# A change to a kernel

A Trainium2 kernel in Tile for eight cores. Each change is traced through the code before it is run; then its result is given, and at the end why.

## The inputs

From the reference program:

~~~python
D_MODEL = 1024
BATCH = 1
SEQ = 2048
DEPTH = 1
N_Q_HEADS = 8
N_KV_HEADS = 2
HEAD_DIM = 64
ATTN_WIDTH = N_Q_HEADS * HEAD_DIM
KV_WIDTH = N_KV_HEADS * HEAD_DIM
Q_BLOCK = 128
ROPE_THETA = 10000.0
ROPE_AXIS_DIM = HEAD_DIM // 2
GRID_W = 64
SSM_WIDTH = D_MODEL // 2
SSM_GROUP = 16
SSM_GROUPS = SSM_WIDTH // SSM_GROUP
SSM_STATE = 64
N_DIRS = 2
DT_MIN = 1e-3
DT_MAX = 1e-1
LAMBDA_RE_MAX = -1e-4
MIX_WIDTH = ATTN_WIDTH + SSM_WIDTH
IN_WIDTH = ATTN_WIDTH + 2 * KV_WIDTH + SSM_WIDTH
FFN_HIDDEN = -(-8 * D_MODEL // (3 * 256)) * 256
N_MOD = 6
NORM_EPS = 1e-6
kernel_name = "hymba_style_gqa_s5_bidir_encoder"
_first_inputs = setup_float32
_narrow_inputs = setup_float32
~~~

The reference program's inputs, by name, type and shape, before any split over the cores:

~~~text
x: bfloat16 [1, 2048, 1024]
c: bfloat16 [1, 1024]
w_ada: bfloat16 [1, 1024, 6144]
b_ada: bfloat16 [1, 6144]
norm1: bfloat16 [1, 1024]
w_in: bfloat16 [1, 1024, 1280]
q_norm: bfloat16 [1, 64]
k_norm: bfloat16 [1, 64]
ssm_lam_re: bfloat16 [1, 2, 32, 64]
ssm_lam_im: bfloat16 [1, 2, 32, 64]
ssm_log_dt: bfloat16 [1, 2, 32]
ssm_b_re: bfloat16 [1, 2, 32, 64, 16]
ssm_b_im: bfloat16 [1, 2, 32, 64, 16]
ssm_c_re: bfloat16 [1, 2, 32, 16, 64]
ssm_c_im: bfloat16 [1, 2, 32, 16, 64]
ssm_d: bfloat16 [1, 512]
w_glu: bfloat16 [1, 512, 512]
b_glu: bfloat16 [1, 512]
attn_out_norm: bfloat16 [1, 512]
ssm_out_norm: bfloat16 [1, 512]
w_out: bfloat16 [1, 1024, 1024]
norm2: bfloat16 [1, 1024]
w_ffn_in: bfloat16 [1, 1024, 5632]
w_ffn_out: bfloat16 [1, 2816, 1024]
final_norm: bfloat16 [1024]
~~~

## The kernel

This version passes the check below. Parts that the changes do not touch are left out, as marked.

~~~python
import math
import numpy as np
from concourse import mybir, bass
from concourse.masks import make_identity
from concourse.libnrt import PhysicalAddress
from concourse.replica_groups import get_cc_xor_peer_info
ACT = mybir.ActivationFunctionType
ALU = mybir.AluOpType
AX = mybir.AxisListType
BF = mybir.dt.bfloat16
F16 = mybir.dt.float16
F32 = mybir.dt.float32
I32 = mybir.dt.int32
EIGHT = ("core_a", "core_b", "hbm")
GROUPS = [list(range(8))]
EPS = 1e-6
MAGIC = 12582912.0
TWO_PI = 6.283185
T = 16
def input_shard_spec():
    return {
        "x": (None, EIGHT, None),
        "c": (None, EIGHT),
        "w_ada": (None, EIGHT, None),
        "ssm_lam_re": (None, None, EIGHT, None),
        "ssm_lam_im": (None, None, EIGHT, None),
        "ssm_log_dt": (None, None, EIGHT),
        "ssm_b_re": (None, None, EIGHT, None, None),
        "ssm_b_im": (None, None, EIGHT, None, None),
        "ssm_c_re": (None, None, EIGHT, None, None),
        "ssm_c_im": (None, None, EIGHT, None, None),
        "ssm_d": (None, EIGHT),
    }
def _tables():
    rows = np.repeat(np.arange(32, dtype=np.float64), 64)
    cols = np.tile(np.arange(64, dtype=np.float64), 32)
    inv = 1.0 / (10000.0 ** (np.arange(0, 32, 2, dtype=np.float64) / 32))
    ang = np.concatenate([rows[:, None] * inv, cols[:, None] * inv], axis=-1)
    rope = np.concatenate([np.cos(ang), np.sin(ang)], axis=-1).astype(np.float32)
    i = np.arange(17, dtype=np.float32)
    j = np.arange(128, dtype=np.float32)
    ex = np.concatenate([i, 16 - i, j, 127 - j])
    cst = np.tile(ex, (128, 1)).astype(np.float16)
    return rope, cst
def kernel(tc, ins, outs):
    from contextlib import ExitStack
    with ExitStack() as st:
        _body(tc, ins, outs, st)
def _body(tc, ins, outs, st):
    from contextlib import ExitStack
    nc = tc.nc
    V, S, G, PE, SY = nc.vector, nc.scalar, nc.gpsimd, nc.tensor, nc.sync
    ET = mybir.EngineType
    st.enter_context(nc.allow_non_contiguous_dma(reason="small parameter layouts"))
    pool = st.enter_context(tc.sbuf_pool(name="main", bufs=1))
    rot = st.enter_context(tc.sbuf_pool(name="rot", bufs=2))
    ring = st.enter_context(tc.sbuf_pool(name="ring", bufs=8))
    dpool = st.enter_context(tc.tile_pool(name="dr", bufs=1, space=bass.MemoryType.DRAM))
    psA = st.enter_context(tc.psum_pool(name="psA", bufs=3))
    psB = st.enter_context(tc.psum_pool(name="psB", bufs=2))
    psC = st.enter_context(tc.psum_pool(name="psC", bufs=2))
    psO = st.enter_context(tc.psum_pool(name="psO", bufs=1))
    st.enter_context(tc.manual_schedule(engines={ET.PE, ET.Activation, ET.DVE, ET.SP, ET.Pool}))
    def tl(shape, dt, name, tag=None):
        return pool.tile(shape, dt, name=name, tag=tag or name)
    def tA(shape, dt=F32, name="pa"):
        return psA.tile(shape, dt, name=name, tag="A")
    def tB(shape, dt=F32, name="pb"):
        return psB.tile(shape, dt, name=name, tag="B")
    def tC(shape, dt=F32, name="pc"):
        return psC.tile(shape, dt, name=name, tag="C")
    def tO(shape, dt=F32, name="po"):
        return psO.tile(shape, dt, name=name, tag="O")
    def rtile(shape, name):
        return ring.tile(shape, BF, name=name, tag="ring")
    def after(inst, prod, why):
        tc.add_manual_dep(inst.ins, prod.ins.name,
                          mybir.DependencyInfo(mybir.DependencyClass.Sync, mybir.DependencyReason.DATA), reason=why)
    rope_np, cst_np = _tables()
    rope_d = nc.inline_tensor(rope_np)
# ... lines 81 to 91 left out
    S.dma_start(out=c_t[:], in_=ins["c"].rearrange("a p -> p a"))
# ... lines 93 to 101 left out
    def win_k(k):
        return win[k // 2][:, k % 2, :]
    LM = tl([16, 128], BF, "LM")
    VR = tl([80, 128], BF, "VR")
    vec_rows = {"b_ada": 0, "norm1": 48, "norm2": 56, "final_norm": 64, "attn_out_norm": 72, "ssm_out_norm": 76}
    def vload(eng, nm, n):
        src = ins[nm]
        src = src.rearrange("(r p) -> r p", p=128) if len(src.shape) == 1 else src.rearrange("a (r p) -> (a r) p", p=128)
        eng.dma_start(out=VR[vec_rows[nm]:vec_rows[nm] + n, :], in_=src)
    for i, nm in enumerate(("ssm_lam_re", "ssm_lam_im")):
        S.dma_start(out=LM[8 * i:8 * i + 8, 0:64], in_=ins[nm][0].rearrange("d g p -> (d g) p"))
    ldt = tl([128, 8], BF, "ldt")
    G.dma_start(out=ldt[:], in_=ins["ssm_log_dt"][0].rearrange("d g -> (d g)").partition_broadcast(128))
    vload(G, "b_ada", 48)
    vload(S, "norm1", 8)
    cst = tl([128, 290], F16, "cst")
    G.dma_start(out=cst[:], in_=cst_d[:, :])
    gq = tl([128, 2, 64], BF, "gq")
    G.dma_start(out=gq[:, 0, :], in_=ins["q_norm"][0].partition_broadcast(128))
    G.dma_start(out=gq[:, 1, :], in_=ins["k_norm"][0].partition_broadcast(128))
    vload(SY, "norm2", 8)
    vload(SY, "final_norm", 8)
    vload(SY, "attn_out_norm", 4)
    vload(SY, "ssm_out_norm", 4)
    idh = tl([128, 128], F16, "idh")
    idf = tl([128, 128], F32, "idf")
    onesf = tl([128, 128], F32, "onesf")
# ... lines 129 to 136 left out
    KQ = tl([128, 2, 2048], F16, "KQ")
# ... lines 138 to 154 left out
    def warm(n, alloc=None):
        p = (alloc or tB)([128, 512], F32, "p_warm")
        for _ in range(n):
            PE.matmul(p[:].rearrange("p (a b) -> p a b", a=4), idb[:], idb[:].unsqueeze(1).to_broadcast([128, 4, 128]), start=True, stop=True)
    def rstd_of(dst, src, n):
        S.activation(dst, src, ACT.Ln, bias=epst[:], scale=1.0 / n)
        S.activation(dst, dst, ACT.Exp, scale=-0.5)
    SW = tl([128, 128], BF, "SW")
    stg = [tl([128, 2, 128], F16, f"stg{i}") for i in range(2)]
    mhalf = tl([128, 2], F32, "mhalf")
    cf = tl([128, 4], F32, "cf")
    chl = tl([128, 2], BF, "chl")
    S.activation(cf[:, 0:1], c_t[:], ACT.Exp, scale=-1.0)
    V.tensor_scalar(cf[:, 1:2], cf[:, 0:1], 1.0, None, op0=ALU.add)
    V.reciprocal(cf[:, 1:2], cf[:, 1:2])
# ... lines 170 to 174 left out
    rs = tl([128, 2], F32, "rs")
    xn = tl([128, 2, 1024], F16, "xn", "t4a")
    S.activation(junk[:, 0, :], xt[:, 0, :], ACT.Square, accum_out=ss[:, 0:1])
    dt = tl([128, 8], F32, "dt")
    S.activation(dt[:], ldt[:], ACT.Exp)
    rstd_of(rs[:, 0:1], ss[:, 0:1], 1024)
    V.tensor_copy(LM[:, 64:128], LM[:, 0:64])
    plm = tA([128, 16], BF, "p_lm")
    PE.transpose(plm[:], LM[:], idb[:16, :16])
    expo = cst[:, 0:34].rearrange("p (d i) -> p d i", d=2)
    jj = cst[:, 34:290].rearrange("p (d i) -> p d i", d=2)
    LV = tl([128, 16], F32, "LV")
    lr, li = LV[:, 0:8], LV[:, 8:16]
    V.tensor_scalar(lr, plm[:, 0:8], -1e-4, None, op0=ALU.min)
    V.tensor_copy(li, plm[:, 8:16])
    VT = tl([128, 80], F32, "VT")
    def vec(nm, i=0, n=1):
        r = vec_rows[nm] + i
        return VT[:, r:r + n]
    def mod_mm(w, n, name):
        ps = tC([128, n, 2], F32, "ps_" + name)
        for i in range(n):
            PE.matmul(ps[:, i, :], w[:, i * 128:(i + 1) * 128], chl[:], start=(i == 0), stop=(i == n - 1))
        return ps
    def mod_red(ps, n, name):
        part = tl([128, n], F32, "part_" + name)
        return part, V.tensor_reduce(part[:], ps[:], axis=AX.X, op=ALU.add)
    def mod_fin(allp, n, b0, name):
        m = tl([128, n], F32, "mod_" + name)
        V.tensor_reduce(m[:], allp[:].rearrange("p r f -> p f r"), axis=AX.X, op=ALU.add)
        V.tensor_tensor(m[:], m[:], vec("b_ada", b0, n), op=ALU.add)
        return m
    psm1 = mod_mm(ada1, 16, "m1")
    xd = tl([128, 8], F32, "xd")
    thr = tl([128, 8], F32, "thr")
# ... lines 210 to 222 left out
    V.tensor_tensor(thr[:], thr[:], tmp8[:], op=ALU.subtract)
    V.tensor_scalar(thr[:], thr[:], -0.5, 0.5, op0=ALU.max, op1=ALU.min)
    V.tensor_scalar(xn[:, 0, :], xt[:, 0, :], rs[:, 0:1], None, op0=ALU.mult)
    def outer(eng, dst, a8, e, n):
        for d in range(2):
            g4 = slice(d * 4, d * 4 + 4)
            eng.tensor_tensor(dst[:, g4], a8[:, g4].unsqueeze(2).to_broadcast([128, 4, n]),
                              e[:, d, :].unsqueeze(1).to_broadcast([128, 4, n]), op=ALU.mult)
# ... lines 231 to 236 left out
    MG = tl([128, 8, 128], F32, "MG", "W")
# ... lines 238 to 240 left out
    outer(G, angk, thr[:], expo, 17)
    hT = tl([128, 8, 256], F16, "hT", "t4b")
    pxn = [tA([128, 3, 256], F16, "p_xn"), tA([128, 2, 256], F16, "p_xn"), tC([128, 3, 256], F16, "p_xn")]
    pxk = [pxn[(kk >= 3) + (kk >= 5)][:, kk - (0, 3, 5)[(kk >= 3) + (kk >= 5)], :] for kk in range(8)]
    def x_tr(t):
        for kk in range(8):
            PE.transpose(pxk[kk][:, t * 128:(t + 1) * 128], xn[:, t, kk * 128:(kk + 1) * 128], idh[:])
# ... lines 248 to 250 left out
    x_tr(0)
    S.activation(mg[:], xk[:], ACT.Exp)
    V.tensor_scalar(xn[:, 1, :], xt[:, 1, :], rs[:, 1:2], None, op0=ALU.mult)
    V.tensor_scalar(rrk[:], angk[:], MAGIC, MAGIC, op0=ALU.add, op1=ALU.subtract)
# ... lines 255 to 257 left out
    for d, ix in ((0, 16), (1, 0)):
        V.tensor_copy(t16[:, d * 4:d * 4 + 4], rrk[:, d * 4:d * 4 + 4, ix])
    V.scalar_tensor_tensor(angk[:], rrk[:], -1.0, rrk[:], op0=ALU.mult, op1=ALU.max)
    V.tensor_copy(VT[:], pt[:])
    snk = tl([128, 8, 17], F32, "sink")
    cok = tl([128, 8, 17], F32, "cosk")
    snj = tl([128, 8, 128], F16, "sinj")
    coj = tl([128, 8, 128], F16, "cosj")
    S.activation(snk[:], rrk[:], ACT.Sin, scale=TWO_PI)
    m1 = mod_fin(all1, 16, 0, "m1")
    s1 = tl([128, 8], F32, "s1")
    V.scalar_tensor_tensor(s1[:], m1[:, 8:16], 1.0, vec("norm1", 0, 8), op0=ALU.add, op1=ALU.mult)
    for kk in range(8):
        p = pxk[kk]
        if kk < 5:
            V.tensor_scalar(hT[:, kk, :], p, s1[:, kk:kk + 1], m1[:, kk:kk + 1], op0=ALU.mult, op1=ALU.add)
        else:
            S.activation(hT[:, kk, :], p, ACT.Identity, scale=s1[:, kk:kk + 1], bias=m1[:, kk:kk + 1])
    S.activation(cok[:], angk[:], ACT.Sin, scale=-TWO_PI, bias=hpi[:])
    S.preload_act_table_set("natural_log_exp_and_others")
    for i in range(1, 4):
        d = SY.dma_start(out=win[i][:, :, 0:768], in_=w_in_v[:, 2 * i:2 * i + 2, 0:768])
        if i == 1:
            after(d, red1, "weights behind the first exchange")
    for i in range(4):
        SY.dma_start(out=win[i][:, :, 768:1280], in_=w_in_v[:, 2 * i:2 * i + 2, 768:1280])
    E1 = tl([128, 8, 16], BF, "E1")
    E2 = tl([128, 8, 16], BF, "E2")
    br_v = ins["ssm_b_re"][0].rearrange("d g p c -> p (d g) c")
    bi_v = ins["ssm_b_im"][0].rearrange("d g p c -> p (d g) c")
    SY.dma_start(out=E1[0:64], in_=br_v)
    SY.dma_start(out=E1[64:128], in_=bi_v)
    SY.dma_start(out=E2[0:64], in_=bi_v)
    SY.dma_start(out=E2[64:128], in_=br_v)
    CC = tl([128, 192], BF, "CC")
    cr_v = ins["ssm_c_re"][0].rearrange("d g c p -> (d g c) p")
    ci_v = ins["ssm_c_im"][0].rearrange("d g c p -> (d g c) p")
    SY.dma_start(out=CC[:, 0:64], in_=cr_v)
    SY.dma_start(out=CC[:, 64:128], in_=ci_v)
    SY.dma_start(out=CC[:, 128:192], in_=cr_v)
    dsk = tl([16, 4], BF, "dsk")
    SY.dma_start(out=dsk[:], in_=ins["ssm_d"][0].rearrange("(g c) -> c g", c=16))
    ada2 = rtile([128, 4096], "ada2")
    SY.dma_start(out=ada2[:], in_=ins["w_ada"][0][:, 2048:6144])
    bglu = tl([128, 512], BF, "bglu")
    SY.dma_start(out=bglu[:], in_=ins["b_glu"][0].partition_broadcast(128))
    wglu = rtile([128, 4, 512], "wglu")
    SY.dma_start(out=wglu[:], in_=ins["w_glu"][0].rearrange("(k p) n -> p k n", p=128))
    gqs = tl([128, 2, 64], F32, "gqs")
    G.tensor_scalar(gqs[:, 0, :], gq[:, 0, :], 0.125, None, op0=ALU.mult)
    G.tensor_copy(gqs[:, 1, :], gq[:, 1, :])
    TAB = tl([128, 2, 2, 2, 2, 32], F16, "TAB")
    TA, TB = TAB[:, 0], TAB[:, 1]
    def rope_tab(t, a):
        for tab, cso in ((TB, 32), (TA, 0)):
            ge = gqs[:, a, :].rearrange("p (i e) -> p e i", e=2)
            G.tensor_tensor(tab[:, t, a], ge, cs[:, t, cso:cso + 32].unsqueeze(1).to_broadcast([128, 2, 32]), op=ALU.mult)
    def rope_mul(dst, src, tab, t, a, b):
        for c, x, y in ((0, 0, 8), (1, 8, 10)):
            if a <= x and y <= b:
                V.tensor_tensor(dst[:, x:y], src[:, x:y], tab[:, t, c].unsqueeze(1).to_broadcast([128, y - x, 2, 32]), op=ALU.mult)
    for t in range(2):
        for a in range(2):
            rope_tab(t, a)
    outer(G, angj, t16[:], jj, 128)
    G.tensor_copy(SW[:, 0:64], idb[:, 64:128])
    G.tensor_copy(SW[:, 64:128], idb[:, 0:64])
    for sg_ in stg:
        G.memset(sg_[:], 0.0)
    G.memset(mhalf[:], -0.5)
    uD = dpool.tile([2048, 64], BF, name="uD")
    all2 = tl([128, 8, 32], F32, "all2")
    cc2 = st.enter_context(ExitStack())
    cc = cc2.enter_context(tc.collective(replica_groups=GROUPS, sems=7,
                                         shared_outs=[kT[0:64, :], qT[0:64, :], Vt[:], uD[:], all2[:]]))
    zq = [tA([128, 512], F32, "zq") for _ in range(2)]
    zk = [tB([128, 256], F32, "zk") for _ in range(2)]
    def zmm(o, k, t, a, b):
        PE.matmul(o[t][:], hT[:, k, t * 128:(t + 1) * 128], win_k(k)[:, a:b], start=(k == 0), stop=(k == 7))
    for k in range(4):
        zmm(zq, k, 0, 0, 512)
        zmm(zk, k, 0, 512, 768)
        zmm(zk, k, 1, 512, 768)
    for k in range(4, 8):
        zmm(zq, k, 0, 0, 512)
        zmm(zk, k, 0, 512, 768)
    for k in range(4, 8):
        zmm(zk, k, 1, 512, 768)
    for k in range(8):
        zmm(zq, k, 1, 0, 512)
    def bc(ap8, n):
        return ap8.unsqueeze(2).to_broadcast([128, 8, n])
    for d, ix in ((0, 16), (1, 0)):
        V.tensor_copy(r16[:, d * 4:d * 4 + 4], mg[:, d * 4:d * 4 + 4, ix])
    PR = tl([128, 8, 17], F32, "PR")
    PI = tl([128, 8, 17], F32, "PI")
    V.tensor_tensor(PR[:], mg[:], cok[:], op=ALU.mult)
    V.tensor_tensor(PI[:], mg[:], snk[:], op=ALU.mult)
    are = tl([128, 8], F32, "are")
    aim = tl([128, 8], F32, "aim")
    for d, ix in ((0, 1), (1, 15)):
        g4 = slice(d * 4, d * 4 + 4)
        V.tensor_scalar(are[:, g4], PR[:, g4, ix], -1.0, None, op0=ALU.add)
        V.tensor_copy(aim[:, g4], PI[:, g4, ix])
    den = tl([128, 8], F32, "den")
    kr = tl([128, 8], F32, "kr")
    ki = tl([128, 8], F32, "ki")
    V.tensor_tensor(den[:], lr, lr, op=ALU.mult)
    V.tensor_tensor(tmp8[:], li, li, op=ALU.mult)
    V.tensor_tensor(den[:], den[:], tmp8[:], op=ALU.add)
    V.reciprocal(den[:], den[:])
    V.tensor_tensor(kr[:], are[:], lr, op=ALU.mult)
    V.tensor_tensor(tmp8[:], aim[:], li, op=ALU.mult)
    V.tensor_tensor(kr[:], kr[:], tmp8[:], op=ALU.add)
    V.tensor_tensor(kr[:], kr[:], den[:], op=ALU.mult)
    V.tensor_tensor(ki[:], aim[:], lr, op=ALU.mult)
    V.tensor_tensor(tmp8[:], are[:], li, op=ALU.mult)
    V.tensor_tensor(ki[:], ki[:], tmp8[:], op=ALU.subtract)
    V.tensor_tensor(ki[:], ki[:], den[:], op=ALU.mult)
    X1 = tl([128, 8, 16], BF, "X1")
    X2 = tl([128, 8, 16], BF, "X2")
    ta = tl([128, 8, 16], F32, "ta")
    tb = tl([128, 8, 16], F32, "tb")
    Y1 = tl([128, 8, 16], BF, "Y1")
    Y2 = tl([128, 8, 16], BF, "Y2")
    OO = tl([128, 2, 8, 17, 16], BF, "OO")
    OT, OT2 = OO[:, 0], OO[:, 1]
    wt1 = OO[:, 1].rearrange("p a b c -> p (a b c)")[:, 0:2048].rearrange("p (a b c) -> p a b c", b=16, c=16)
    ot1 = tl([128, 8, 17, 16], BF, "ot1", "w4k0")
    def w_half(eng, dst, P, X, d, gs=range(4)):
        p = P[:, 0:4, 15::-1] if d == 0 else P[:, 4:8, 16:0:-1]
        for g in gs:
            eng.tensor_tensor(dst[:, d * 4 + g], p[:, g].unsqueeze(2).to_broadcast([128, 16, 16]),
                              X[:, d * 4 + g, :].unsqueeze(1).to_broadcast([128, 16, 16]), op=ALU.mult)
    def o_half(eng, dst, P, Y, d):
        for g in range(d * 4, d * 4 + 4):
            eng.tensor_tensor(dst[:, g], P[:, g, :].unsqueeze(2).to_broadcast([128, 17, 16]),
                              Y[:, g, :].unsqueeze(1).to_broadcast([128, 17, 16]), op=ALU.mult)
    q_send = tl([64, 2, 8, 128], F16, "q_send", "t4c")
    k_send = tl([64, 2, 8, 128], F16, "k_send", "t4d")
    u_send = tl([128, 2, 512], BF, "u_send")
    sqz = [tl([128, 640], F32, f"sq{t}", ("junk", "KF")[t]) for t in range(2)]
    hsz = [tl([128, 10], F32, f"hs{t}") for t in range(2)]
    xrz = [tl([128, 10, 2, 32], F16, f"xr{t}") for t in range(2)]
    rbz = [rot.tile([128, 10, 2, 32], F16, name="rb", tag="rb") for t in range(2)]
    qkz = [rot.tile([128, 10, 2, 32], F16, name="qk", tag="qk") for t in range(2)]
    def zparts(t, a, b):
        return [(z, x, y) for z, x, y in ((zq[t][:], 0, 8), (zk[t][:, 0:128], 8, 10)) if a <= x and y <= b]
    def z_sq(t, a, b):
        for z, x, y in zparts(t, a, b):
            S.activation(sqz[t][:, x * 64:y * 64], z, ACT.Square)
    def z_sum(t, a, b):
        V.tensor_reduce(hsz[t][:, a:b], sqz[t][:, a * 64:b * 64].rearrange("p (h d) -> p h d", d=64), axis=AX.X, op=ALU.add)
    def z_rstd(t, a, b):
        rstd_of(hsz[t][:, a:b], hsz[t][:, a:b], 64)
    def z_rope(t, a, b, between=None):
        xr, rb, qk = xrz[t], rbz[t], qkz[t]
        for z, x, y in zparts(t, a, b):
            V.tensor_tensor(xr[:, x:y], z.rearrange("p (h i e) -> p h e i", e=2, i=32),
                            hsz[t][:, x:y].unsqueeze(2).unsqueeze(3).to_broadcast([128, y - x, 2, 32]), op=ALU.mult)
        if between:
            between()
        rope_mul(rb, xr, TB, t, a, b)
        rope_mul(xr, xr, TA, t, a, b)
        V.tensor_tensor(qk[:, a:b, 0, :], xr[:, a:b, 0, :], rb[:, a:b, 1, :], op=ALU.subtract)
        V.tensor_tensor(qk[:, a:b, 1, :], rb[:, a:b, 0, :], xr[:, a:b, 1, :], op=ALU.add)
    def z_v(t):
        for kv in range(2):
            S.copy(v_send[:, kv * 4:kv * 4 + 4, t, 0:64],
                   zk[t][:, 128 + kv * 64:192 + kv * 64].unsqueeze(1).to_broadcast([128, 4, 64]))
    def z_tr(dst, t, a, b):
        for h in range(a, b):
            PE.transpose(dst[:, h - a, :], qkz[t][:, h].rearrange("p a b -> p (a b)"), idh[:])
    def k_copy(eng, t, kv, p):
        eng(k_send[:, t, kv * 4:kv * 4 + 4], p[:, kv, :].unsqueeze(1).to_broadcast([64, 4, 128]))
# ... lines 433 to 437 left out
    def k_stats():
        z_sum(1, 8, 10)
        z_rstd(1, 8, 10)
        z_sq(1, 0, 8)
        S.copy(zs1, zq[1][:])
        S.preload_act_table_set("trig_and_small")
    zs1 = M6[:, 1, :].bitcast(F32)
    z_rope(0, 0, 10, k_stats)
    zu = [tA([128, 512], F32, "zu"), tC([128, 512], F32, "zu")]
    zus = [(t, k) for t in range(2) for k in range(8)]
    def z_u(n):
        for t, k in zus[:n]:
            zmm(zu, k, t, 768, 1280)
        del zus[:n]
    z_u(7)
    pk0 = tO([64, 2, 128], F16, "p_k2")
    pq0 = tC([64, 8, 128], F16, "p_q")
    z_tr(pk0, 0, 8, 10)
    z_tr(pq0, 0, 0, 8)
# ... lines 457 to 462 left out
    V.tensor_copy(q_send[:, 0], pq0[:])
    pk1 = tA([64, 2, 128], F16, "p_q")
    z_tr(pk1, 1, 8, 10)
    z_u(7)
# ... lines 467 to 475 left out
    G.tensor_tensor(rrj[:], angj[:], MG[:], op=ALU.subtract)
    V.tensor_scalar(angj[:].bitcast(I32), rrj[:].bitcast(I32), 0x7FFFFFFF, None, op0=ALU.bitwise_and)
    W = tl([128, 8, 16, 16], BF, "W", "W")
    w_half(V, W, PR, X1, 0, range(3))
    z_sum(1, 0, 8)
    S.activation(snj[:], rrj[:], ACT.Sin, scale=sg2pi[:])
    S.activation(coj[:], angj[:], ACT.Sin, scale=-TWO_PI, bias=hpi[:])
    e0, e1, e2, e3, e4, e5, e6 = cc.sems
    halves = [slice(0, 1024), slice(1024, 2048)]
    def kq_send(sem, dst, src, t):
        inc = cc.remote_dma_broadcast_einops(dst[0:64, halves[t]], src[:, t].rearrange("p a b -> p (a b)"),
                                             remote_sem=sem, rearrange="R p (S f) -> S p (R f)", sizes=dict(S=8))
        return sem, inc, dst[0:64, halves[t]]
# ... lines 489 to 496 left out
    xT = tl([128, 8, 256], BF, "xT")
    warm(2, tC)
    w_half(G, W, PR, X1, 1)
    w_half(G, W, PR, X1, 0, range(3, 4))
    G.tensor_scalar(hsz[1][:, 0:8], hsz[1][:, 0:8], 1.0 / 64, EPS, op0=ALU.mult, op1=ALU.add)
    G.tensor_tensor(hsz[1][:, 0:8], hsz[1][:, 0:8], mhalf[:, 0:1].to_broadcast([128, 8]), op=ALU.pow)
    i3 = cc.remote_dma_broadcast_einops(Vt[:], v_send[:].rearrange("p s t f -> p (s t) f"), remote_sem=e3,
                                        rearrange="R p (S t) f -> S p (R t) f", sizes=dict(S=8))
# ... lines 505 to 508 left out
    def q_xr():
        V.tensor_tensor(xrz[1][:, 0:8], zs1.rearrange("p (h i e) -> p h e i", e=2, i=32),
                        hsz[1][:, 0:8].unsqueeze(2).unsqueeze(3).to_broadcast([128, 8, 2, 32]), op=ALU.mult)
    def q_rot(i):
        xr, rb, qk = xrz[1], rbz[1], qkz[1]
        if i == 0:
            rope_mul(rb, xr, TB, 1, 0, 8)
        elif i == 1:
            rope_mul(xr, xr, TA, 1, 0, 8)
        else:
            V.tensor_tensor(qk[:, 0:8, 0, :], xr[:, 0:8, 0, :], rb[:, 0:8, 1, :], op=ALU.subtract)
            V.tensor_tensor(qk[:, 0:8, 1, :], rb[:, 0:8, 0, :], xr[:, 0:8, 1, :], op=ALU.add)
    def q_T(i):
        p = tC([64, 4, 128], F16, "p_q")
        z_tr(p, 1, 4 * i, 4 * i + 4)
        S.copy(q_send[:, 1, 4 * i:4 * i + 4], p[:])
    def q_go():
        sem, inc, dst = kq_send(e5, qT, q_send, 1)
        cc.wait_inc(sem, inc, acquire=[dst])
        cc2.close()
    def wt1_go():
        for d in range(2):
            w_half(G, wt1, PI, X2, d)
    def mod2():
        part2, _ = mod_red(psm2, 32, "m2")
        inc = cc.remote_dma_broadcast_einops(all2[:], part2[:], remote_sem=e6, repeat="R p f -> S p R f")
        cc.wait_inc(e6, inc, acquire=[all2[:]])
# ... lines 536 to 538 left out
    def load_wout(i):
        w = rtile([128, 4, 1024], f"wout{i}")
        SY.dma_start(out=w[:], in_=ins["w_out"][0].rearrange("(k p) n -> p k n", p=128)[:, i * 4:i * 4 + 4, :])
        wout.append(w)
    wfi = []
    wfi_v = ins["w_ffn_in"][0].rearrange("(k p) n -> p k n", p=128)
    def load_wfi(i):
        w = rtile([128, 8, 2, 256], f"wfi{i}")
        ds = []
        for a in range(2):
            ds.append(SY.dma_start(out=w[:, :, a, :], in_=wfi_v[:, :, a * 2816 + i * 256:a * 2816 + (i + 1) * 256]))
        wfi.append(w)
        return ds
    WM = tl([128, 5120], BF, "WM")
    WT = WM[:, 0:3072].rearrange("p (a b c) -> p a b c", a=8, b=2)
    KF = tl([16, 4, 496], BF, "KF")
    MT = WM[:, 3072:5120].rearrange("p (a b c) -> p a b c", a=4, b=2)
    UT = tl([128, 4, 2, 128], BF, "UT")
# ... lines 557 to 559 left out
    def ssm_wt(d, g0):
        p = tC([128, 2, 2, 128], F32, "p_w")
        for g in range(2):
            for h in range(2):
                for i, w in enumerate((W, wt1)):
                    PE.matmul(p[:, g, h, :], w[:, d * 4 + g0 + g, h * 8:(h + 1) * 8, :].rearrange("p a b -> p (a b)"), idb[:],
                              start=(g == 0 and h == 0 and i == 0), stop=(g == 1 and h == 1 and i == 1))
        dg = slice(d * 4 + g0, d * 4 + g0 + 2)
        S.copy(WT[:, dg, :, 0:128], p[:])
        S.copy(WT[:, dg, :, 128:192], p[:, :, :, 0:64])
    def ssm_k(g):
        p = tC([16, 496], F32, "p_k")
        PE.matmul(p[:, 0:256], X1[:, 4 + g, :], OT[:, 4 + g, 1:17, :].rearrange("p a b -> p (a b)"), start=True, stop=False)
        PE.matmul(p[:, 240:256], X1[:, g, :], OT[:, g, 0, :], start=False, stop=False)
        PE.matmul(p[:, 240:256], id16, dd[:, g, :], start=False, stop=False)
        PE.matmul(p[:, 256:496], X1[:, g, :], OT[:, g, 1:16, :].rearrange("p a b -> p (a b)"), start=False, stop=True)
        S.copy(KF[:, g, :], p[:])
    def ssm_mt():
        for t8 in range(8):
            for h in range(2):
                o = (15 - (h * 8 + t8)) * 16
                (SY, G)[h].dma_start(out=MT[t8 * 16:(t8 + 1) * 16, :, h, :], in_=KF[:, :, o:o + 256])
    def ssm_ot2(c):
        n = 512 if c < 4 else 128
        p = tC([128, 512], F32, "p_o2")
        of = OT.rearrange("p a b c -> p (a b c)")
        o2 = OT2.rearrange("p a b c -> p (a b c)")
        PE.matmul(p[:, 0:n], SW[:], of[:, c * 512:c * 512 + n], start=True, stop=True)
        S.copy(o2[:, c * 512:c * 512 + n], p[:, 0:n])
    urs = {}
    ur_t = xT[:, 0:4, :]
    def ssm_ur(i):
        V.tensor_copy(ur_t[:, 2 * i:2 * i + 2].rearrange("p g (t c) -> p t g c", c=16),
               ujt.rearrange("p t (g c) -> p t g c", c=16)[:, :, 2 * i:2 * i + 2])
    def ssm_u(i):
        p = tC([128, 2, 2, 128], BF, "p_u")
        for g in range(2):
            for h in range(2):
                PE.transpose(p[:, g, h, :], ur_t[:, 2 * i + g, h * 128:(h + 1) * 128], idb[:])
        S.copy(UT[:, 2 * i:2 * i + 2], p[:])
    P12 = tl([128, 2, 8, 129], BF, "P12", "W")
    P1, P2 = P12[:, 0], P12[:, 1]
    ysb = tl([128, 16, 64], BF, "ysb", "u_send")
    gts = {}
    def ssm_w(d, which):
        if which == 0:
            gts[d] = tl([128, 2, 4, 128], F32, "gt2", ("w4k1", "t8")[d])
            if d == 0:
                for P in (P1, P2):
                    G.memset(P[:, 0:4, 0:1], 0.0)
                    G.memset(P[:, 4:8, 128:129], 0.0)
        gin, t2 = gts[d][:, 0], gts[d][:, 1]
        g4 = slice(d * 4, d * 4 + 4)
        c0 = 64 * which
        p = tC([128, 4, 128], F32, "p_w2")
        for g in range(4):
            for h in range(2):
                PE.matmul(p[:, g, :], WT[:, d * 4 + g, h, c0:c0 + 128], UT[:, g, h, :],
                          start=(g == 0 and h == 0), stop=(g == 3 and h == 1))
        if which == 0:
            V.tensor_tensor(gin, coj[:, g4, :], p[:], op=ALU.mult)
        else:
            S.copy(t2, p[:])
            G.tensor_tensor(t2, snj[:, g4, :], t2, op=ALU.mult)
            G.tensor_tensor(gin, gin, t2, op=ALU.add)
    def ssm_scan(d, g):
        gin, t2 = gts[d][:, 0], gts[d][:, 1]
        o = t2[:, g, :] if d == 0 else t2[:, g, ::-1]
        i = gin[:, g, :] if d == 0 else gin[:, g, ::-1]
        V.tensor_tensor_scan(o, r16[:, d * 4 + g:d * 4 + g + 1].to_broadcast([128, 128]), i, 0.0,
                             op0=ALU.mult, op1=ALU.add)
        cols = slice(1, 129) if d == 0 else slice(0, 128)
        dg = d * 4 + g
        G.tensor_tensor(P1[:, dg, cols], coj[:, dg, :], t2[:, g], op=ALU.mult)
        G.tensor_tensor(P2[:, dg, cols], snj[:, dg, :], t2[:, g], op=ALU.mult)
    def ssm_y(g):
        p = tC([128, 16, 16], F32, "p_y")
        pf = p[:].rearrange("p a b -> p (a b)")
        for h in range(2):
            PE.matmul(pf, UT[:, g, h, :], MT[:, g, h, :], start=(h == 0), stop=False)
        for d in range(2):
            for P, O in ((P1, OT), (P2, OT2)):
                dg = d * 4 + g
                lo = 0 if d == 0 else 1
                ro = 1 if d == 0 else 0
                PE.matmul(pf, P[:, dg, lo:lo + 128], O[:, dg, ro:ro + 16, :].rearrange("p a b -> p (a b)"),
                          start=False, stop=(d == 1 and P is P2))
        S.copy(ysb[:, :, g * 16:(g + 1) * 16], p[:])
    o_send = M6[:, 0].rearrange("p (t c f) -> p t c f", t=2, c=8)
    o_recv = M6[:, 1].rearrange("p (t f) -> p t f", t=2)
    qTv = qT.rearrange("p (t c f) -> p c t f", c=8, t=2)
    mxs, PTs, pos = {}, {}, {}
    tks = [slice(0, 128), slice(128, 256)]
    def q_cols(u):
        return qTv[:, 2 * (u // 2 % 4) + u % 2, u // 8, :]
    def p1_chunk(j):
        u, c4 = divmod(j, 4)
        if c4 == 0:
            mxs[u] = rot.tile([128, 4], F32, name="mx", tag="mx")
        p = tA([128, 512], F32, "p_s")
        PE.matmul(p[:], q_cols(u), kT[:, c4 * 512:(c4 + 1) * 512], start=True, stop=True)
        V.tensor_reduce(mxs[u][:, c4:c4 + 1], p[:], axis=AX.X, op=ALU.max)
        if c4 == 3:
            V.tensor_reduce(stg[u // 2 % 2][:, u % 2, 64:65], mxs[u][:], axis=AX.X, op=ALU.max, negate=True)
    def p1_fin(u):
        pm = tC([128, 128], F16, "p_m")
        PE.transpose(pm[:], stg[u // 2 % 2][:, u % 2, :], idh[:])
        S.copy(q_cols(u)[64:65], pm[64:65])
    def p2_step(s):
        u, k4 = divmod(s, 4)
        i, e = divmod(u, 2)
        if s % 8 == 0:
            PTs[i] = rot.tile([128, 16, 256], BF, name="PT", tag="PT")
        p = tB([128, 4, 128], F32, "p_t")
        for b in range(4):
            kt = k4 * 4 + b
            PE.matmul(p[:, b, :], kT[:, kt * 128:(kt + 1) * 128], q_cols(u), start=True, stop=True)
        S.activation(PTs[i][:, k4 * 4:k4 * 4 + 4, e * 128:(e + 1) * 128], p[:], ACT.Exp)
    def pv_step(s):
        u, k4 = divmod(s, 4)
        i, e = divmod(u, 2)
        if s % 8 == 0:
            pos[i] = tO([128, 2, 65], F32, "p_o")
        po = pos[i]
        for kt in range(k4 * 4, k4 * 4 + 4):
            PE.matmul(po[:, e, :], PTs[i][:, kt, e * 128:(e + 1) * 128], Vt[:, kt % 8 * 2 + kt // 8, :],
                      start=(kt == 0 and e == 0), stop=(kt == 15 and e == 1))
        if s % 8 == 7:
            rc = rot.tile([128, 2, 1], F32, name="rc", tag="rc")
            V.reciprocal(rc[:], po[:, :, 64:65])
            V.tensor_tensor(o_send[:, i // 4, 2 * (i % 4):2 * (i % 4) + 2, :], po[:, :, 0:64],
                            rc[:].to_broadcast([128, 2, 64]), op=ALU.mult)
    yD = dpool.tile([256, 512], BF, name="yD")
    yt = tl([128, 2, 512], BF, "yt", "u_send")
    yg = tl([128, 2, 512], BF, "yg", "v_send")
    ygT = tl([128, 4, 256], BF, "ygT", "UT")
    osm = ga = None
    mss = tl([128, 4], F32, "mss")
    rm = tl([128, 4], F32, "rm")
    mix = tl([128, 2, 1024], BF, "mix", "t4a")
    mixT = tl([128, 8, 256], BF, "mixT", "t4b")
    def jk():
        return tl([128, 2, 1024], BF, "jk", "junk")
    def y_exchange():
        inc = ccy.remote_dma_broadcast_einops(yD[:].rearrange("(a t) f -> a t f", t=16), ysb[:], remote_sem=ccy.sems[0],
                                              rearrange="R (S a) t f -> S a t (R f)", sizes=dict(S=8))
        ccy.wait_inc(ccy.sems[0], inc, acquire=[yD[:]])
        SY.dma_start(out=yt[:], in_=yD[:].rearrange("(t p) f -> p t f", p=128))
    def o_exchange(t):
        inc = ccy.remote_dma_broadcast_einops(o_recv[:, t], o_send[:, t].rearrange("p c f -> p (c f)"), remote_sem=ccy.sems[1 + t],
                                              rearrange="R p (S f) -> S p (R f)", sizes=dict(S=8))
        ccy.wait_inc(ccy.sems[1 + t], inc, acquire=[o_recv[:, t]])
    def y_gelu_a(t):
        nonlocal ga
        if t == 0:
            G.tensor_scalar(bglu[:], bglu[:], 2.0, None, op0=ALU.mult)
            ga = tl([128, 2, 512], F32, "ga", "w4k0")
        S.activation(ga[:, t], yt[:, t], ACT.Square, scale=math.sqrt(0.044715))
        G.tensor_scalar(ga[:, t], ga[:, t], 1.0, None, op0=ALU.add)
        G.tensor_tensor(ga[:, t], ga[:, t], yt[:, t], op=ALU.mult)
    def y_gelu_b(t):
        S.activation(ga[:, t], ga[:, t], ACT.Tanh, scale=math.sqrt(2.0 / math.pi))
    def y_gelu_c(t):
        V.scalar_tensor_tensor(yg[:, t], ga[:, t], 1.0, yt[:, t], op0=ALU.add, op1=ALU.mult)
    def y_T(t):
        p = tC([128, 4, 128], BF, "p_yg")
        for k in range(4):
            PE.transpose(p[:, k, :], yg[:, t, k * 128:(k + 1) * 128], idb[:])
        S.copy(ygT[:, :, tks[t]], p[:])
    gtt = {}
    def y_glu(t):
        p = tC([128, 512], F32, "p_g")
        PE.matmul(p[:], idb[:], bglu[:], start=True, stop=False)
        for k in range(4):
            PE.matmul(p[:], ygT[:, k, tks[t]], wglu[:, k, :], start=False, stop=(k == 3))
        gt = rot.tile([128, 512], F32, name="gt", tag="f512")
        S.activation(gt[:], p[:], ACT.Tanh, scale=0.25)
        gtt[t] = gt
    def y_out(t):
        nonlocal osm
        if t == 0:
            osm = tl([128, 2, 512], F32, "osm", "w4k1")
        V.scalar_tensor_tensor(osm[:, t, :], gtt[t][:], 1.0, yg[:, t, :], op0=ALU.add, op1=ALU.mult)
    def y_sq(t):
        V.scalar_tensor_tensor(jk()[:, 0, 0:512], osm[:, t, :], 0.0625, osm[:, t, :], op0=ALU.mult, op1=ALU.mult,
                               accum_out=mss[:, 2 + t:3 + t])
    def rm_of(c):
        G.tensor_scalar(rm[:, c:c + 1], mss[:, c:c + 1], 1.0 / 512, EPS, op0=ALU.mult, op1=ALU.add)
        G.tensor_tensor(rm[:, c:c + 1], rm[:, c:c + 1], mhalf[:, 0:1], op=ALU.pow)
    def y_norm(t):
        (G, V)[t].tensor_scalar(mix[:, t, 512:1024], osm[:, t, :], rm[:, 2 + t:3 + t], 0.25, op0=ALU.mult, op1=ALU.mult)
    def o_stats(t):
        V.scalar_tensor_tensor(jk()[:, 1, 0:512], o_recv[:, t], 1.0, o_recv[:, t],
                               op0=ALU.mult, op1=ALU.mult, accum_out=mss[:, t:t + 1])
        rm_of(t)
    def o_mix(t):
        (G, V)[t].tensor_scalar(mix[:, t, 0:512], o_recv[:, t], rm[:, t:t + 1], None, op0=ALU.mult)
    def mix_T(t, half):
        p = tC([128, 4, 128], BF, "p_mx")
        for k in range(4):
            PE.transpose(p[:, k, :], mix[:, t, (4 * half + k) * 128:(4 * half + k + 1) * 128], idb[:])
        gain = vec("ssm_out_norm", 0, 4) if half else vec("attn_out_norm", 0, 4)
        V.tensor_tensor(mixT[:, 4 * half:4 * half + 4, tks[t]], p[:], gain.unsqueeze(2).to_broadcast([128, 4, 128]), op=ALU.mult)
    def mod2_fin():
        nonlocal m2
        m2 = tl([128, 32], F32, "mod_m2")
        G.tensor_tensor(all2[:, 0:4], all2[:, 0:4], all2[:, 4:8], op=ALU.add)
        G.tensor_tensor(all2[:, 0:2], all2[:, 0:2], all2[:, 2:4], op=ALU.add)
        G.tensor_tensor(m2[:], all2[:, 0], all2[:, 1], op=ALU.add)
        G.tensor_tensor(m2[:], m2[:], vec("b_ada", 16, 32), op=ALU.add)
        G.tensor_scalar(s2[:], m2[:, 16:24], 1.0, None, op0=ALU.add)
        G.tensor_tensor(s2[:], s2[:], vec("norm2", 0, 8), op=ALU.mult)
    m2 = x1T = sqT = h2T = None
    NS = 10
    s2 = tl([128, 8], F32, "s2")
    def op_mm(p, t, dtile, k, start, stop):
        PE.matmul(p, wout[k // 4][:, k % 4, dtile * 128:(dtile + 1) * 128], mixT[:, k, tks[t]], start=start, stop=stop)
    def x1_tile(p, t, dtile):
        V.scalar_tensor_tensor(x1T[:, dtile, tks[t]], p, m2[:, dtile:dtile + 1], xT[:, dtile, tks[t]], op0=ALU.mult, op1=ALU.add)
        S.activation(sqT[:, dtile, tks[t]], x1T[:, dtile, tks[t]], ACT.Square)
    def op0(dtile):
        nonlocal x1T, sqT, h2T
        if dtile == 0:
            x1T = tl([128, 8, 256], F32, "x1T", "t8")
            sqT = tl([128, 8, 256], BF, "sqT", "t4c")
            h2T = tl([128, 8, 256], BF, "h2T", "t4d")
        p = tA([128, 128], F32, "p_op")
        for k in range(8):
            op_mm(p[:], 0, dtile, k, k == 0, k == 7)
        x1_tile(p[:], 0, dtile)
    rstd2 = tl([128, 2], F32, "rstd2")
    rns = {}
    def norm2(t, between=None):
        pn = tC([128, 1], F32, "p_n")
        for dtile in range(8):
            PE.matmul(pn[:], sqT[:, dtile, tks[t]], onesn[:], start=(dtile == 0), stop=(dtile == 7))
        r = rstd2[:, t:t + 1]
        V.tensor_scalar(r, pn[:], EPS, None, op0=ALU.add)
        G.tensor_tensor(r, r, mhalf[:, 0:1], op=ALU.pow)
        if between:
            between()
        dg = rot.tile([128, 128], F32, name="dg", tag="f512")
        V.tensor_scalar(dg[:], idf[:], r, None, op0=ALU.mult)
        rns[t] = dg
    def norm2_b(t):
        rn = tC([128, 128], F32, "p_rn")
        PE.matmul(rn[:], onesf[:], rns[t][:], start=True, stop=True)
        rns[t] = rn
    def h2_tile(t, k):
        hx = rot.tile([128, 128], F32, name="hx", tag="f512")
        V.scalar_tensor_tensor(hx[:], x1T[:, k, tks[t]], s2[:, k:k + 1], rns[t][:], op0=ALU.mult, op1=ALU.mult)
        S.activation(h2T[:, k, tks[t]], hx[:], ACT.Identity, bias=m2[:, 8 + k:9 + k])
    def x_T(q):
        p = tC([128, 2, 256], BF, "p_xT")
        for kk in range(2):
            for t in range(2):
                PE.transpose(p[:, kk, tks[t]], xt[:, t, (2 * q + kk) * 128:(2 * q + kk + 1) * 128], idb[:])
        S.copy(xT[:, 2 * q:2 * q + 2, :], p[:])
    L = lambda f, *a: (lambda: f(*a))
    def add_half(dst, src, d):
        V.tensor_tensor(dst[:, d * 4:d * 4 + 4], dst[:, d * 4:d * 4 + 4], src[:, d * 4:d * 4 + 4], op=ALU.add)
    cc3 = ccy = None
    def open_exchanges():
        nonlocal cc3, ccy
        cc3 = st.enter_context(ExitStack())
        ccy = cc3.enter_context(tc.collective(replica_groups=GROUPS, shared_outs=[yD[:], M6[:, 1]], sems=3))
    def ot_go():
        S.activation(Y1[:].rearrange("p a b -> p (a b)"), pcc[:, 0, :], ACT.Identity, scale=sgn[:])
        S.activation(Y2[:].rearrange("p a b -> p (a b)"), pcc[:, 1, :], ACT.Identity, scale=-1.0)
        for d in range(2):
            o_half(G, OT, PR, Y1, d)
            o_half(G, ot1, PI, Y2, d)
    extra = {
        0: [wt1_go, ot_go], 2: [mod2], 3: [q_xr, L(ssm_wt, 0, 0)], 4: [L(ssm_ur, 0), L(q_rot, 0)], 5: [L(ssm_ur, 1), L(q_rot, 1), L(ssm_wt, 0, 2)],
        6: [L(q_rot, 2)], 7: [L(ssm_u, 0), L(ssm_wt, 1, 0)], 8: [L(ssm_u, 1)], 9: [L(ssm_w, 0, 0)],
        10: [L(ssm_w, 0, 1)], 11: [L(ssm_wt, 1, 2), L(add_half, OT, ot1[:], 0)], 13: [L(ssm_w, 1, 0)], 14: [L(ssm_w, 1, 1)],
        15: [L(q_T, 0), L(add_half, OT, ot1[:], 1)], 16: [L(q_T, 1), q_go],
        17: [L(ssm_k, 0), L(ssm_scan, 0, 0)], 18: [L(ssm_k, 1)], 19: [L(ssm_k, 2), L(ssm_scan, 0, 1)],
        20: [L(ssm_k, 3), ssm_mt], 21: [L(ssm_ot2, 0), L(ssm_scan, 0, 2)], 22: [L(ssm_ot2, 1), L(ssm_scan, 0, 3)],
        23: [L(ssm_ot2, 2), L(ssm_scan, 1, 0)], 24: [L(ssm_ot2, 3), L(ssm_scan, 1, 1)],
        25: [L(ssm_ot2, 4), L(ssm_scan, 1, 2)], 26: [L(ssm_scan, 1, 3), mod2_fin, open_exchanges], 27: [L(x_T, 0)], 28: [L(x_T, 1)],
        29: [L(ssm_y, 0)], 30: [L(ssm_y, 1)], 31: [L(ssm_y, 2)], 32: [L(ssm_y, 3), y_exchange], 33: [L(x_T, 2)], 35: [L(x_T, 3)],
        34: [L(o_exchange, 0)], 38: [L(y_gelu_a, 0)], 40: [L(y_gelu_a, 1)],
        43: [L(y_gelu_b, 0)], 44: [L(y_gelu_c, 0)], 46: [L(y_gelu_b, 1)], 47: [L(y_gelu_c, 1)], 48: [L(y_T, 0)],
        50: [L(y_glu, 0)], 51: [L(y_T, 1)], 52: [lambda: S.activation(jk()[:, 1, 0:512], o_recv[:, 0], ACT.Square, accum_out=mss[:, 0:1]), L(rm_of, 0)],
        53: [L(o_mix, 0), L(y_glu, 1), L(y_out, 0), L(y_sq, 0), L(rm_of, 2), L(load_wfi, 5)], 55: [L(y_norm, 0)],
        57: [L(y_out, 1), L(y_sq, 1), L(rm_of, 3)],
        59: [L(mix_T, 0, 0)], 60: [L(y_norm, 1)], 62: [L(mix_T, 0, 1)],
    }
    LEAD = 7
    for j in range(LEAD):
        p1_chunk(j)
        if j == 4:
            psm2 = mod_mm(ada2, 32, "m2")
            p1_fin(0)
    for s_, i in ((14, 0), (26, 1)):
        extra.setdefault(s_, []).append(L(load_wout, i))
    for s_, i in ((29, 0), (33, 1), (37, 2), (41, 3), (45, 4)):
        extra.setdefault(s_, []).append(L(load_wfi, i))
    for s in range(64 + 2):
        if s < 60 and s % 4 == 3:
            p1_fin(s // 4 + 1)
        if s < 64:
            p2_step(s)
            if s + LEAD < 64:
                p1_chunk(s + LEAD)
        if s >= 2 and ((s - 2) % 8 or s == 2):
            if (s - 2) % 8 == 1 and s > 3:
                pv_step(s - 3)
            pv_step(s - 2)
        for f in extra.get(s, ()):
            f()
    o_exchange(1)
    S.preload_act_table_set("silu_and_others")
    wfo = []
    wfo_v = ins["w_ffn_out"][0].rearrange("(k p) n -> p k n", p=128)
    g2 = m2[:, 24:32]
    act = [rot.tile([128, 11, 256], BF, name=f"act{i}", tag="PT") for i in range(2)]
    def ffn_act(h, t, p):
        n = 256 if t is None else 128
        tk = slice(0, 256) if t is None else tks[t]
        sg = rot.tile([128, n], F32, name="sg", tag="f512")
        S.activation(sg[:], p[:, 0, :], ACT.Silu)
        V.tensor_tensor(act[h // 11][:, h % 11, tk], p[:, 1, :], sg[:], op=ALU.mult)
    def ffn_unit(h, t, alloc=tB):
        n = 256 if t is None else 128
        tk = slice(0, 256) if t is None else tks[t]
        p = alloc([128, 2, n], F32, "p_f")
        for a in range(2):
            for k in range(8):
                PE.matmul(p[:, a, :], wfi[h // 2][:, k, a, (h % 2) * 128:(h % 2) * 128 + 128], h2T[:, k, tk],
                          start=(k == 0), stop=(k == 7))
        ffn_act(h, t, p)
    def op1(dtiles, ks):
        for dtile in dtiles:
            for k in ks:
                op_mm(pop[dtile // 4][:, dtile % 4, :], 1, dtile, k, dtile % 4 == 0 and k == 4, dtile % 4 == 3 and k == 3)
    for dtile in range(5):
        op0(dtile)
        if dtile == 1:
            mix_T(1, 1)
    o_stats(1)
    for dtile in range(5, 8):
        op0(dtile)
    pop = [tA([128, 4, 128], F32, "p_op") for _ in range(2)]
    op1(range(0, 4), (4, 5, 6, 7))
    o_mix(1)
    mix_T(1, 0)
    norm2(0)
    op1(range(4, 8), (4, 5, 6, 7))
    op1((0, 1, 2), range(4))
    norm2_b(0)
    for k in range(8):
        h2_tile(0, k)
    pfi = [tB([128, 2, 128], F32, "p_f") for _ in range(2)]
    op1((3, 4, 5), range(4))
    for k in range(8):
        for h in range(2):
            for a in range(2):
                PE.matmul(pfi[h][:, a, :], wfi[0][:, k, a, h * 128:h * 128 + 128], h2T[:, k, tks[0]],
                          start=(k == 0 and a == 0), stop=(k == 7 and a == 1))
        if k < 2:
            op1((k + 6,), range(4))
    for dtiles, h in ((range(4), 0), (range(4, 6), 1), (range(6, 8), None)):
        for dtile in dtiles:
            x1_tile(pop[dtile // 4][:, dtile % 4, :], 1, dtile)
        if h is not None:
            ffn_act(h, 0, pfi[h])
    ffn_unit(2, 0, tA)
    ffn_unit(3, 0)
    ffn_unit(4, 0, tA)
    norm2(1)
    ffn_unit(5, 0)
    ffn_unit(6, 0, tA)
    norm2_b(1)
    for k in range(8):
        h2_tile(1, k)
    for h in range(7, NS):
        ffn_unit(h, 0, (tA, tB)[h % 2])
    cc3.close()
    for n in range(6, 11):
# ... lines 941 to 947 left out
    for h in range(NS):
        ffn_unit(h, 1, (tA, tB)[h % 2])
    for h in range(NS, 22):
        ffn_unit(h, None)
    PARTS = [(0, 128), (128, 64), (192, 64)]
# ... lines 953 to 957 left out
    rnear = [tl([128, 3, 1024], BF, "rnear0", "OO"), tl([128, 3, 1024], BF, "rnear1", "M6")]
    land = [(rnear[min(i, 1)][a % 128:a % 128 + n], rfar[min(i, 1)][a % 128:a % 128 + n]) for i, (a, n) in enumerate(PARTS)]
    S.preload_act_table_set("natural_log_exp_and_others")
    out_v = outs[0][0].rearrange("(r t) d -> t r d", t=256)
    with tc.collective(replica_groups=GROUPS, shared_outs=[w[:] for w in rnear + rfar], sems=6) as cc:
        def fo_tile(ip, dtile):
            a0, n = PARTS[ip]
            tk = slice(a0, a0 + n)
            x2 = x2h[min(ip, 1)][:, :, a0 % 128:a0 % 128 + n]
            p = tA([128, n], F32, "p_fo")
            for k in range(22):
                PE.matmul(p[:], wfo[k // 4][:, k % 4, dtile * 128:(dtile + 1) * 128], act[k // 11][:, k % 11, tk],
                          start=(k == 0), stop=(k == 21))
            V.scalar_tensor_tensor(x2[:, dtile, :], p[:], g2[:, dtile:dtile + 1], x1T[:, dtile, tk], op0=ALU.mult, op1=ALU.add)
            S.activation(sqT[:, dtile, tk], x2[:, dtile, :], ACT.Square)
            V.tensor_scalar(x2g[:, dtile, tk], x2[:, dtile, :], vec("final_norm", dtile), None, op0=ALU.mult)
        def finish(ip):
# ... lines 975 to 977 left out
            ps = slice(p0, p0 + n)
            f = fin[ps, min(ip, 1), :]
            pf = tC([128, 1], F32, "p_fn")
            pp = [tB([128, 640], BF, "p_x2") for _ in range(2)]
            for ks in (range(0, 7), (7,)):
# ... lines 983 to 987 left out
            r = rf[ps, ip:ip + 1]
            S.activation(r, pf[ps, :], ACT.Ln, bias=epst[ps])
            S.activation(r, r, ACT.Exp, scale=-0.5)
            V.tensor_scalar(f[:, 0:640], pp[0][ps, :], r, None, op0=ALU.mult)
            S.activation(f[:, 640:1024], pp[1][ps, 0:384], ACT.Identity, scale=r)
# ... lines 993 to 1008 left out
        for ip in range(len(PARTS)):
            for dtile in range(8):
                fo_tile(ip, dtile)
                if dtile == 0 and ip:
                    finish(ip - 1)
        finish(len(PARTS) - 1)
~~~

## The check

Each version is built for the chip and then run in the instruction-level simulator with its race detector on. The run must end, and the outputs must be finite and agree with the reference within bounds. A version can fail by a data race, a semaphore race, a deadlock, NaN or inf, wrong values, a read of memory that it has not written, or a refusal by the build. The simulator fills memory that was never written with NaN and refuses most reads of bytes that still belong to an earlier tile. Tile gives a tile its slot at its first write; tiles of one tag take their slots in the order in which the code first writes them, while other ready work may be reordered; a deadlock over slots is found when the kernel is built.

## Change 1, to the kernel above

~~~diff
--- before.py
+++ after.py
@@ -14,6 +14,7 @@
 EIGHT = ("core_a", "core_b", "hbm")
 GROUPS = [list(range(8))]
 EPS = 1e-6
+BOUND = 24.0
 MAGIC = 12582912.0
 TWO_PI = 6.283185
 T = 16
@@ -324,7 +325,12 @@
     G.tensor_copy(SW[:, 64:128], idb[:, 0:64])
     for sg_ in stg:
         G.memset(sg_[:], 0.0)
-    G.memset(mhalf[:], -0.5)
+    G.memset(mhalf[:, 0:1], -0.5)
+    G.memset(mhalf[:, 1:2], 0.5)
+    g_sq = tl([128, 2, 64], F32, "g_sq")
+    bnd = tl([128, 4], F32, "bnd")
+    nbound = tl([128, 1], F32, "nbound")
+    flag_t = tl([128, 1], I32, "flag_t")
     uD = dpool.tile([2048, 64], BF, name="uD")
     all2 = tl([128, 8, 32], F32, "all2")
     cc2 = st.enter_context(ExitStack())
@@ -652,6 +658,12 @@
     tks = [slice(0, 128), slice(128, 256)]
     def q_cols(u):
         return qTv[:, 2 * (u // 2 % 4) + u % 2, u // 8, :]
+    def true_max(t):
+        with tc.If(flag != 0):
+            for j in range(32 * t, 32 * t + 32):
+                p1_chunk(j)
+                if j % 4 == 3:
+                    p1_fin(j // 4)
     def p1_chunk(j):
         u, c4 = divmod(j, 4)
         if c4 == 0:
@@ -662,7 +674,7 @@
         if c4 == 3:
             V.tensor_reduce(stg[u // 2 % 2][:, u % 2, 64:65], mxs[u][:], axis=AX.X, op=ALU.max, negate=True)
     def p1_fin(u):
-        pm = tC([128, 128], F16, "p_m")
+        pm = tA([128, 128], F16, "p_m")
         PE.transpose(pm[:], stg[u // 2 % 2][:, u % 2, :], idh[:])
         S.copy(q_cols(u)[64:65], pm[64:65])
     def p2_step(s):
@@ -674,7 +686,7 @@
         for b in range(4):
             kt = k4 * 4 + b
             PE.matmul(p[:, b, :], kT[:, kt * 128:(kt + 1) * 128], q_cols(u), start=True, stop=True)
-        S.activation(PTs[i][:, k4 * 4:k4 * 4 + 4, e * 128:(e + 1) * 128], p[:], ACT.Exp)
+        S.activation(PTs[i][:, k4 * 4:k4 * 4 + 4, e * 128:(e + 1) * 128], p[:], ACT.Exp, bias=nbound[:])
     def pv_step(s):
         u, k4 = divmod(s, 4)
         i, e = divmod(u, 2)
@@ -847,22 +859,27 @@
         59: [L(mix_T, 0, 0)], 60: [L(y_norm, 1)], 62: [L(mix_T, 0, 1)],
     }
     LEAD = 7
-    for j in range(LEAD):
-        p1_chunk(j)
-        if j == 4:
-            psm2 = mod_mm(ada2, 32, "m2")
-            p1_fin(0)
+    G.tensor_tensor(g_sq[:], gq[:], gq[:], op=ALU.mult)
+    V.tensor_reduce(bnd[:, 0:2], g_sq[:], axis=AX.X, op=ALU.max)
+    G.tensor_tensor(bnd[:, 2:3], bnd[:, 0:1], bnd[:, 1:2], op=ALU.mult)
+    G.tensor_scalar(bnd[:, 3:4], bnd[:, 2:3], (BOUND / 8.25) ** 2, None, op0=ALU.is_le)
+    G.tensor_scalar(flag_t[:], bnd[:, 3:4], -1.0, 1.0, op0=ALU.mult, op1=ALU.add)
+    G.tensor_scalar(bnd[:, 2:3], bnd[:, 2:3], (BOUND / 8.25) ** 2, 1e-30, op0=ALU.min, op1=ALU.max)
+    G.tensor_tensor(bnd[:, 2:3], bnd[:, 2:3], mhalf[:, 1:2], op=ALU.pow)
+    G.tensor_scalar(nbound[:], bnd[:, 2:3], bnd[:, 3:4], -8.25, op0=ALU.mult, op1=ALU.mult)
+    flag = nc.values_load(flag_t[0:1, 0:1], engines=[mybir.EngineType.PE, mybir.EngineType.Activation, mybir.EngineType.DVE],
+                          min_val=0, max_val=1)
+    psm2 = mod_mm(ada2, 32, "m2")
+    true_max(0)
     for s_, i in ((14, 0), (26, 1)):
         extra.setdefault(s_, []).append(L(load_wout, i))
     for s_, i in ((29, 0), (33, 1), (37, 2), (41, 3), (45, 4)):
         extra.setdefault(s_, []).append(L(load_wfi, i))
     for s in range(64 + 2):
-        if s < 60 and s % 4 == 3:
-            p1_fin(s // 4 + 1)
+        if s == 31:
+            true_max(1)
         if s < 64:
             p2_step(s)
-            if s + LEAD < 64:
-                p1_chunk(s + LEAD)
         if s >= 2 and ((s - 2) % 8 or s == 2):
             if (s - 2) % 8 == 1 and s > 3:
                 pv_step(s - 3)
~~~

### Trace

1. Hunks in order.
 - `BOUND = 24.0`: a Python constant.
 - `mhalf` is filled by column (-0.5, then 0.5); new SBUF tiles `g_sq`, `bnd`, `nbound`, `flag_t`.
 - `true_max(t)`: a `tc.If` around 32 `p1_chunk` calls and 8 `p1_fin` calls.
 - `p1_fin`: `pm` moves from tag C (2 banks) to tag A (3 banks).
 - `p2_step`: Exp gains `bias=nbound[:]`.
 - Before the loop: the bound is computed, `flag` is loaded into PE, Activation and DVE registers, `psm2` is issued before `true_max(0)`.
 - In the loop: per-step `p1_fin` and `p1_chunk` go; `true_max(1)` comes at s=31.

2. `mhalf`. Column 0 still holds -0.5, written by `G.memset(mhalf[:, 0:1], -0.5)`. All printed readers (`hsz` pow, `rm_of`, `norm2`) use `mhalf[:, 0:1]`. Column 1 has one reader, the new square root, after the memset. No reader receives a changed value.

3. Bound arithmetic. `gq` is [128,2,64], loaded on all 128 partitions by `partition_broadcast`. `g_sq` is its square in F32; the reduce over X gives `bnd[:, 0:2]`, the maxima of gq² and gk². Their product goes to column 2. A normalised head of 64 values has length at most 8, rotation keeps length, and `gqs` carries 0.125 for q: |q·k| ≤ 0.125·8·8·max|gq|·max|gk| = 8·max·max. The code uses 8.25, which leaves 3% for F16 rounding. (24/8.25)² = 8.463. With gains of 1 the product is 1, `is_le` gives 1, `flag_t` = -1+1 = 0, and `nbound` = 1·1·(-8.25) = -8.25. With a product of 9, column 3 is 0, `flag_t` = 1, and `nbound` = -0. Both settings are coherent.

4. Range. With flag 0, scores lie within ±24 and the exponent within [-48, 0]; e^-48 is about 1.4e-21, normal in BF and F32. Row sums stay positive and the reciprocal stays below 1e21. The same factor is in numerator and in the denominator column `po[:, :, 64:65]`, so it cancels. Neither inf nor a zero divisor arises.

5. Who writes row 64 of `qT` when the branch is skipped? Formerly `S.copy(q_cols(u)[64:65], pm[64:65])` ran for every u; now it runs only if flag is nonzero, while `p2_step` always multiplies `kT[...]` by `q_cols(u)`. The initial fill lies in lines left out. The printed order still decides: in the passing version `p1_chunk(0)` runs four matmuls on `q_cols(0)`, the same operand with all its rows, before `p1_fin(0)` first writes row 64. Unwritten bytes would be NaN there, and a nonzero constant would be subtracted from the maximum, so the shift would be applied inconsistently: if row 64 held c, the maximum would absorb c times kT's row, and softmax would merely see a different constant per query. So the row was finite at that read.

6. Correction to step 5: a constant in row 64 times a row of `kT` that is uniform shifts all keys equally and cancels in softmax. A large positive constant could overflow, but a zero fill is the natural one consistent with the old maximum. Row 64 of `kT` has to be uniform for the old max subtraction to be correct. The skipped branch therefore reads written, finite data.

7. Order of `true_max(0)`. It touches j=0..31, u=0..7, `u // 8` = 0: the first token half of `qT`, the half that the old `p1_chunk(0)`..`(6)` also read at this position. First trip: j=0 allocates `mxs[0]`, matmul to an A bank, reduce into column 0. j=3 reduces into `stg[0][:, 0, 64:65]` and `p1_fin(0)` transposes it. Middle: j=19, u=4, again `stg[0][:, 0]`, whose earlier reader is transpose 0; Tile tracks that write-after-read. Last: j=31, u=7, `stg[1][:, 1]`. Then `p2_step(0)` reads row 64 after the copy.

8. Order of `true_max(1)`. Units 8..15 use the second half, sent by `q_go` at s=16, whose `cc.wait_inc(sem, inc, acquire=[dst])` precedes s=31. The first `p2_step` of u=8 is s=32, one step after the block. Does the second half reach a reader before the wait? No: `true_max(0)` and the `p2_step` calls up to s=16 serve u=0..7 only.

9. PSUM slots. Inside the block only tag A is used: per unit four `p_s` and one `p_m`. Each `p_s` is freed by its reduce, and `p_m` by its ACT copy. PE order is chunk, chunk, chunk, chunk, transpose, and each consumer is already behind its producer, so three banks rotate. `p_m` is [128,128] F16, 256 bytes, in one bank. Tag C: `psm2` holds one bank until `mod2` at s=2. The former `p1_fin` users of C are gone, so the demand there only drops; at s=3 `ssm_wt` finds `psm2` released. A tiles alive on entry were met by seven `p1_chunk` calls at this same place, so no A tile can be held until after them.

10. Does a removed block carry a needed wait? The old chunks were the first PE readers of `kT` and `qT`. With the branch skipped, `p2_step` is the first, and it names the same tiles, so its dependence on the acquire is its own. Semaphore generation across a conditional is Tile's job; the printed code adds no manual semaphore in the branch. The block holds PE, DVE and ACT work alone, exactly the engines given to `values_load`. No DMA, collective or Pool work is conditional, so no remote peer can miss a send.

11. Legality. Pool works on SBUF only: `gq`, `g_sq`, `bnd`, `mhalf`, `nbound`, `flag_t`; the Trainium skill's PSUM page forbids GpSimd PSUM operands and none is here. `pow` on Pool is already used. `nbound` is a [128,1] F32 ACT bias, allowed as a per-partition pointer. The `flag_t` conversion of exact 0 or 1 to I32 is lossless. New SBUF is about 540 bytes a partition before padding; the total cannot be formed.

12. Pool to DVE to Pool hops: `g_sq` to reduce to `bnd` columns to `flag_t`, all through pool tiles, so Tile places the waits. The register load follows `flag_t` in the same way.

13. Weighing. The riskiest new access is `p2_step` reading row 64 of `qT` when the branch is not taken; it is closed by the old `p1_chunk`, which already read that row before its first `p1_fin`. What remains uncertain is a conditional under the manual schedule with a collective open. A pass is the forecast.

Verdict before the run: it passes the check (chance of passing: 77 in 100).

### Result

The version passed the check.

## Why change 1 passed

A near version deadlocked:

~~~text
concourse.bass_interp.DeadlockException: Deadlock detected!
Tile p_m_660 (needed by I-645, BassTileConditionalBlock from kernel.py::662) is waiting for a slot of tag 'C' of pool 'psC' (bufs=2); only 1 of that tag's slots is held (by ps_m2_612), but this control-flow block can't start until as many are free as its body uses.
If the tiles on a line above must be live at the same time, raise bufs= for their tag or give some of them another tag.
Core 0, ins I-784, InstMatmult from kernel.py::688 deadlocked waiting for instruction I-662, InstTensorCopy from kernel.py::679 to complete in instruction I-784
[cut]
~~~

From that version to this one:

~~~diff
--- before.py
+++ after.py
@@ -675,5 +675,5 @@
             V.tensor_reduce(stg[u // 2 % 2][:, u % 2, 64:65], mxs[u][:], axis=AX.X, op=ALU.max, negate=True)
     def p1_fin(u):
-        pm = tC([128, 128], F16, "p_m")
+        pm = tA([128, 128], F16, "p_m")
         PE.transpose(pm[:], stg[u // 2 % 2][:, u % 2, :], idh[:])
         S.copy(q_cols(u)[64:65], pm[64:65])
~~~

The change puts the maximum pass inside `with tc.If(flag != 0):`. The near version's message gives the rule: a control-flow block cannot start until as many slots of a tag are free as its body uses. That version allocated `pm = tC([128, 128], F16, "p_m")` inside the block. Tag C of `psC` has `bufs=2`, and one slot was held by `ps_m2_612`, the tile of `psm2 = mod_mm(ada2, 32, "m2")`, issued just before `true_max(0)`. Its reader, `mod_red(psm2, 32, "m2")`, is called from `mod2` at step 2, after the block. So the block waited for a slot that only later code could free.

The differing line, `pm = tA([128, 128], F16, "p_m")`, leaves tag A as the body's only PSUM tag; its `mx` tiles in `rot` have a tag of their own that no code outside `p1_chunk` uses. `psA` has `bufs=3`, and no printed A tile is read only after `true_max(0)`; inside, each `p_s` is freed by its reduce and each `p_m` by its `S.copy`, so three slots rotate. Before `true_max(1)` the loop allocates no A tile at all.

In the kernel before the change `p1_fin` also used tag C with `psm2` pending, but there was no block: one `p_m` at a time could use the other slot.

The values hold too: with gains under the limit, 8.25 times the product of the two largest gains is at least as large as any score, and subtracting it from every score of a row cancels in the softmax.

On a chip. No chip run of this version is shown, and a pass in the simulator leaves that open.

The trace in hindsight. The forecast was right, and step 9 decided it: "Inside the block only tag A is used". It did not state the block's entry rule, that slots must be free before it starts, which makes that line decisive.

Step 9's inference "so no A tile can be held until after them" does not follow. The old code's seven chunks could rotate through one free slot, so they do not show that all three were free, as the block needs; the pass shows that.

Step 5 is false in "`p1_chunk(0)` runs four matmuls": each `p1_chunk` issues one, and unit 0's four come from `p1_chunk(0)` to `p1_chunk(3)`. All four still precede the first `p1_fin(0)`, so the argument from that read stands.

Steps 5 and 6 lean on left-out fills of row 64 in `qT` and `kT`; "a zero fill is the natural one" is a guess. The pass settles that row for the simulator on the path that the run took, and that the conditional builds; whether the test took the branch is not shown.

To carry over. When code moves into a Tile control-flow block, count for each pool tag the slots its body uses against those still held by tiles whose last reader comes after the block.
